# A change to a kernel

A Trainium2 kernel in raw Bass for eight cores. Each change is traced through the code before it is run; then its result is given, and at the end why.

## The inputs

From the reference program:

~~~python
D_MODEL = 1024
BATCH = 4
SEQ = 8192
DEPTH = 1
MIX_WIDTH = D_MODEL
SSD_WIDTH = MIX_WIDTH // 2
SSD_HEAD_DIM = 64
SSD_HEADS = SSD_WIDTH // SSD_HEAD_DIM
SSD_GROUPS = 2
SSD_HEADS_PER_GROUP = SSD_HEADS // SSD_GROUPS
D_STATE = 128
CONV_K = 5
CHUNK = 128
ATTN_WIDTH = MIX_WIDTH - SSD_WIDTH
HEAD_DIM = 64
ATTN_HEADS = ATTN_WIDTH // HEAD_DIM
ATTN_KV_HEADS = 2
Q_PER_KV = ATTN_HEADS // ATTN_KV_HEADS
WINDOW = 128
BLOCK = 128
ROPE_DIMS = HEAD_DIM // 4
ROPE_THETA = 500000.0
D_FF = 2816
N_MOD = 9
EPS = 1e-6
DT_MIN = 0.001
DT_MAX = 0.1
A_MIN = 1.0
A_MAX = 16.0
CONV_DIM = SSD_WIDTH + 2 * SSD_GROUPS * D_STATE
N_DT = 2 * SSD_HEADS
KV_WIDTH = ATTN_KV_HEADS * HEAD_DIM
S_Z = SSD_WIDTH
S_XBC = S_Z + CONV_DIM
S_DT = S_XBC + N_DT
S_Q = S_DT + ATTN_WIDTH
S_K = S_Q + KV_WIDTH
IN_WIDTH = S_K + KV_WIDTH
def setup_inputs(seed: int = 0) -> dict:
    key = jax.random.key(seed)
    ks = jax.random.split(key, 24)
    f32 = jnp.float32
    L = DEPTH
    def nrm(k, shape, s):
        return jax.random.normal(k, shape, f32) * s
    x = nrm(ks[0], (BATCH, SEQ, D_MODEL), 1.0)
    c = nrm(ks[1], (BATCH, D_MODEL), 1.0)
    positions = jnp.tile(jnp.arange(SEQ, dtype=jnp.int32)[None, :], (BATCH, 1))
    w_ada = nrm(ks[2], (L, D_MODEL, N_MOD * D_MODEL), 0.5 * D_MODEL ** -0.5)
    b_ada = nrm(ks[3], (L, N_MOD * D_MODEL), 0.01)
    norm_ffn1 = 1.0 + nrm(ks[4], (L, D_MODEL), 0.01)
    ffn1_wg = nrm(ks[5], (L, D_MODEL, D_FF), D_MODEL ** -0.5)
    ffn1_wu = nrm(ks[6], (L, D_MODEL, D_FF), D_MODEL ** -0.5)
    ffn1_wd = nrm(ks[7], (L, D_FF, D_MODEL), D_FF ** -0.5)
    norm_mix = 1.0 + nrm(ks[8], (L, D_MODEL), 0.01)
    w_in = nrm(ks[9], (L, D_MODEL, IN_WIDTH), D_MODEL ** -0.5)
    conv_w = nrm(ks[10], (L, CONV_K, CONV_DIM), CONV_K ** -0.5)
    conv_b = nrm(ks[11], (L, CONV_DIM), 0.01)
    dt0 = jnp.exp(jax.random.uniform(ks[12], (L, 2, SSD_HEADS), f32, math.log(DT_MIN), math.log(DT_MAX)))
    dt_bias = dt0 + jnp.log(-jnp.expm1(-dt0))
    a_log = jnp.log(jax.random.uniform(ks[13], (L, 2, SSD_HEADS), f32, A_MIN, A_MAX))
    d_skip = 1.0 + nrm(ks[14], (L, SSD_HEADS), 0.01)
    ssd_norm_w = 1.0 + nrm(ks[15], (L, SSD_WIDTH), 0.01)
    q_norm_w = 1.0 + nrm(ks[16], (L, HEAD_DIM), 0.01)
    k_norm_w = 1.0 + nrm(ks[17], (L, HEAD_DIM), 0.01)
    sink_logit = nrm(ks[18], (L, ATTN_HEADS), 0.5)
    w_out = nrm(ks[19], (L, MIX_WIDTH, D_MODEL), MIX_WIDTH ** -0.5)
    norm_ffn2 = 1.0 + nrm(ks[20], (L, D_MODEL), 0.01)
    ffn2_wg = nrm(ks[21], (L, D_MODEL, D_FF), D_MODEL ** -0.5)
    ffn2_wu = nrm(ks[22], (L, D_MODEL, D_FF), D_MODEL ** -0.5)
    ffn2_wd = nrm(ks[23], (L, D_FF, D_MODEL), D_FF ** -0.5)
    return {"x": x, "c": c, "positions": positions, "w_ada": w_ada, "b_ada": b_ada,
            "norm_ffn1": norm_ffn1, "ffn1_wg": ffn1_wg, "ffn1_wu": ffn1_wu, "ffn1_wd": ffn1_wd,
            "norm_mix": norm_mix, "w_in": w_in, "conv_w": conv_w, "conv_b": conv_b,
            "dt_bias": dt_bias, "a_log": a_log, "d_skip": d_skip, "ssd_norm_w": ssd_norm_w,
            "q_norm_w": q_norm_w, "k_norm_w": k_norm_w, "sink_logit": sink_logit, "w_out": w_out,
            "norm_ffn2": norm_ffn2, "ffn2_wg": ffn2_wg, "ffn2_wu": ffn2_wu, "ffn2_wd": ffn2_wd}
~~~

## The kernel

This version passes the check below. Parts that the changes do not touch are left out, as marked.

~~~python
import math
import itertools
import numpy as np
from contextlib import ExitStack
import concourse.bass as bass
import concourse.mybir as mybir
from concourse.bass_utils import run_bass_kernel_spmd
F32 = mybir.dt.float32; BF16 = mybir.dt.bfloat16; I32 = mybir.dt.int32
AF = mybir.ActivationFunctionType; ALU = mybir.AluOpType; AX = mybir.AxisListType
D = 1024; KC = 8; FF = 2816; FC = 22; INW = 2320
EPS = 1e-6
NSMALL = 848
# ... lines 13 to 15 left out
    def __init__(self, sem, step, keys, earlier=None):
        self.sem = sem; self.step = step; self.earlier = earlier
        self.order = list(keys); self.n = 0
# ... lines 19 to 21 left out
    def at(self, key):
        return self.sem, self.value[key]
    def tick(self, key):
        assert self.order[self.n] == key, (self.order[self.n], key)
        assert self.earlier is None or self.earlier.n == len(self.earlier.order)
        self.n += 1
        return self.sem, self.step
# ... lines 29 to 31 left out
    def wait_ge(self, sem, v):
        if self.seen.get(sem.name, 0) < v:
            self.seen[sem.name] = v
            self.e.wait_ge(sem, v)
# ... lines 36 to 54 left out
def build(S, debug=False):
# ... lines 56 to 58 left out
    ext_in = lambda n, sh, dt=F32: nc.dram_tensor(n, sh, dt, kind="ExternalInput").ap()
    scr = lambda n, sh, dt: nc.dram_tensor(n, sh, dt, kind="Internal").ap()
    xT = ext_in("xT", [D, S]); small = ext_in("small", [128, NSMALL]); pos_in = ext_in("pos", [128, NCH], I32)
    w_ada = ext_in("w_ada", [D, 9 * D])
    wg_in = [ext_in("wg1", [D, FF]), ext_in("wg2", [D, FF])]
    wu_in = [ext_in("wu1", [D, FF]), ext_in("wu2", [D, FF])]
    wd_in = [ext_in("wd1", [FF, D]), ext_in("wd2", [FF, D])]
    w_in_d = ext_in("w_in", [D, INW]); w_out_d = ext_in("w_out", [D, D])
    outT = nc.dram_tensor("outT", [D, SH], F32, kind="ExternalOutput").ap()
    wgb = [scr(f"wgb{i}", [11, 128, KC * 256], BF16) for i in range(2)]
    wub = [scr(f"wub{i}", [11, 128, KC * 256], BF16) for i in range(2)]
    wdb = [scr(f"wdb{i}", [8, 128, FC * 128], BF16) for i in range(2)]
    winb = scr("winb", [8, 128, KC * 256], BF16); DGD = scr("DGD", [8, 128, 640], BF16)
# ... lines 72 to 77 left out
    wav = by_kc(w_ada); xTv = by_kc(xT); X1v = by_kc(X1); outv = by_kc(outT); winv = by_kc(w_in_d)
    svg = [w.rearrange("(kc p) (s f) -> s p kc f", p=128, f=256) for w in wg_in]
    svu = [w.rearrange("(kc p) (s f) -> s p kc f", p=128, f=256) for w in wu_in]
    svd = [w.rearrange("(fc p) (m c) -> m p fc c", p=128, c=128) for w in wd_in]
    order = list(range(NT3)) + [F0] + list(range(NT1 - 1, F0, -1))
# ... lines 83 to 89 left out
        T = order[i]
# ... lines 91 to 98 left out
    with es:
        C = lambda n, sh, dt=F32: sbuf(nc, es, n, sh, dt)
        sm = C("sm", [O_SNW])
        ones_bf = C("ones_bf", [128], BF16); ident = C("ident", [128], BF16)
        LEb = C("LEb", [128], BF16); GEb = C("GEb", [128], BF16); GTb = C("GTb", [128], BF16); LTb = C("LTb", [128], BF16)
        LEf = C("LEf", [128]); GEf = C("GEf", [128]); onesf = C("onesf", [128])
        NEGp = C("NEGp", [128], BF16); NEGn = C("NEGn", [128], BF16)
        cosT = C("cosT", [NH + 4, 8]); sinT = C("sinT", [NH + 4, 8])
# ... lines 107 to 128 stand in the diff
        dt0 = T("dt0", [4, 16]); dt1 = T("dt1", [4, 16]); dt2 = T("dt2", [4, 16]); dt3 = T("dt3", [4, 16]); cst = T("cst", [2, 64])
# ... lines 130 to 154 left out
        ps = [t[:, :] for t in pst]; psb = [t[:, :].bitcast(BF16) for t in pst]
        sem = lambda n: es.enter_context(nc.semaphore(n))
        def sig(name, keys, earlier=None):
            return Signal(earlier.sem if earlier else sem(name), 1, keys, earlier)
# ... lines 159 to 173 stand in the diff
        s_sqB = sig("sqB", [(i, k) for i in TI for k in range(2)]); s_ssB = sig("ssB", [(i, k) for i in TI for k in range(2)]); s_rsB = sig("rstdB", TI)
        norms = [("A", 0)] + [n for i in range(NT1 - 1) for n in ([("B", i - 1)] if i else []) + [("A", i + 1)]] + [("B", NT1 - 2), ("B", NT1 - 1)] + [("A", i) for i in range(NT1, NI)]
        scaled = [(k, i, kc) for k, i in norms for kc in range(8)]; nth = {k: n for n, k in enumerate(scaled)}
# ... lines 177 to 184 left out
        s_hist = sig("xpre_edge", range(-1, NT1))
# ... lines 186 to 209 left out
        def conv_range(i, cc):
            if i == NT1: return xe, 0, 0, 256
            if i == 0: return xpre, 0, 128, 384
# ... lines 213 to 218 stand in the diff
            e = q.e
            def bank(key):
                b = 5 + next(turn) % 3
                where[key] = b
                if b in freed: q.wait_ge(*freed[b])
                return b
            def norm_sum(sq, squared, summed, kind, i, k):
                q.wait_ge(*squared.at((i, k)))
                if k == 0 and 4 in freed: q.wait_ge(*freed[4])
                for j in range(4):
# ... lines 229 to 234 stand in the diff
                if is_far(i):
# ... lines 236 to 241 left out
                m.then_inc(*s_kv.tick((i, k))); freed[b] = s_kve.at((i, k))
            def xproj(i, cc):
# ... lines 244 to 247 left out
                m.then_inc(*s_xp.tick((i, cc))); freed[b] = s_xe.at((i, cc))
# ... lines 249 to 315 left out
            def pre(i):
                q_at = {17: 0, 21: 1, 25: 2, 29: 3}; z_at = {15: 0, 19: 1, 23: 2, 27: 3}
                for s in range(38):
                    if s == 0: norm_sum(sqB, s_sqB, s_ssB, "B", i, 1)
                    if s == 5:
                        kv(i, 0)
                        if not is_far(i): kv(i, 1)
                    if s == 6 and not is_far(i): kv(i, 2); kv(i, 3)
                    if 7 <= s < 7 + nblk(i): xproj(i, s - 7)
                    if 9 <= s < 9 + nblk(i): conv(i, s - 9)
                    if s == 11: dt_sums(i)
                    if s == 13 and not is_far(i): k_tr(i)
                    if is_own(i):
                        if s - 4 in q_at: q_tr(i, q_at[s - 4])
                        if s in z_at: zq(i, z_at[s], 4, s_z, s_sz)
                        if s in q_at: zq(i, q_at[s], 6, s_q, s_qe)
                    for n, (c, j) in enumerate(chunks(i)):
                        b = 18 + 5 * n
                        if s == b: transposes(i, c, j)
                        if c < NH:
                            if s == b: cb(i, c, j)
                            if s == b + 1: seg(c, 0); seg(c, 1)
                            if s == b + 3: y(c, j)
                            if s == b + 4: state(c, xwf, s_sf, "sf", s_hf.at(c))
                        if s == b + 4: state(c, xwb, s_sb, "sb", s_sbt.at(c) if c < NH + 3 else s_hbf.at(c))
                    yield
# ... lines 342 to 367 left out
            def y_tr(n):
# ... lines 369 to 371 left out
                m.then_inc(*s_yt3.tick(n)); freed[k] = s_ym.at(n)
            def out(i, m):
# ... lines 374 to 376 left out
                o.then_inc(*s_om.tick((i, m))); freed[k] = s_x2.at((i, m))
            def post(i):
                n0 = 3 + 4 * (i - NT1)
                for s in range(38):
                    for j in range(4):
# ... lines 382 to 384 left out
                            yb(n); score(n, 0)
# ... lines 386 to 404 stand in the diff
                    for _ in itertools.chain(pre(LASTF), end(), post(NT1)): pass
                side = pre(i - 1) if 0 < i < NT1 else post(i + 1) if NT1 <= i < NI - 1 else iter(())
                q.wait_ge(*s_un.at(("A", i, 7)))
                for s in range(11):
# ... lines 409 to 432 stand in the diff
                        o.then_inc(*s_d.tick((i, m, k)))
                        if k == 0 and i + 1 < NT1 and m in (1, 3): norm_sum(sqA, s_sqA, s_ssA, "A", i + 1, m // 2)
                        if k == 0 and i < NT1 and m == 6: norm_sum(sqB, s_sqB, s_ssB, "B", i, 0)
                        next(side, None)
        def act_program(q):
            e = q.e
            e_free = []
            def square(i, k, sq, xs_, signal):
                e.activation(out=sq, in_=xa[i % 2][:, 4 * k:4 * k + 4, :], func=AF.Square).then_inc(*signal.tick((i, k)))
# ... lines 442 to 445 left out
            def root(kind, i, summed, signal):
# ... lines 447 to 449 left out
                e.activation(out=rstd, in_=ps[4][:, 0:512], func=AF.Ln, scale=1.0 / D, bias=epsv).then_inc(*q.own()); q.sync()
# ... lines 451 to 490 left out
            def taps(w):
                e.dma_start(out=DG[w % 2], in_=DGD[cq[w][1]].rearrange("p (k n) -> p k n", n=128)).then_inc(*s_dg[w % 2].tick(cq[w]))
            def slab(w):
                i, k = WR[w]
                s = {0: 2, 1: 3, 2: 4, 3: 5, 4: 0, 5: 1, 6: 6, 7: 7}[k]
                e.dma_start(out=wr[w % 2], in_=winb[s].rearrange("p (kc n) -> p kc n", n=256)).then_inc(*s_wr[w % 2].tick(WR[w]))
# ... lines 497 to 537 left out
            def pre(i):
# ... lines 539 to 584 left out
            def ymT_out(i, n):
# ... lines 586 to 588 left out
                e.activation(out=ymT[:, :, cols], in_=psb[where["ytr", n]][:, 0:1024].rearrange("p (a b) -> p a b", b=128), func=AF.Copy).then_inc(*s_ym.tick(n))
            def post(i):
                n0 = 3 + 4 * (i - NT1)
                for s in range(38):
                    for j in range(4):
                        n = n0 + j
                        if s == 6 * j:
                            if j > 0: ymT_out(i, n - 1)
# ... lines 597 to 633 stand in the diff
                        if m == 0: q.wait_ge(*s_xl[(i + 1) % 2].at((i + 1, 3)))
# ... lines 635 to 642 left out
        def dve_program(q):
            e = q.e
            def step(i):
                i.then_inc(*q.own()); q.sync()
            def scale(kind, i, which, u, kcs):
                for kc in kcs:
                    n = nth[kind, i, kc]
                    q.wait_ge(*s_nt.at((kind, i, kc)))
                    e.tensor_scalar(out=u[:, kc, :], in0=nt[n % 2], scalar1=Am[:, which * 8 + kc:which * 8 + kc + 1], scalar2=Bm(which, kc), op0=ALU.mult, op1=ALU.add).then_inc(*s_un.tick((kind, i, kc)))
# ... lines 652 to 745 left out
            def pre(i):
                q_at = {17: 0, 21: 1, 25: 2, 29: 3}; z_at = {15: 0, 19: 1, 23: 2, 27: 3}
                for s in range(38):
                    if 2 <= s < 6:
                        if s == 2 and i > 0: q.wait_ge(*(s_q.at((i - 1, 3)) if is_own(i - 1) else s_xp.at((i - 1, nblk(i - 1) - 1))))
                        scale("B", i, 1, u2, (2 * s - 4, 2 * s - 3))
                    if s == 6: dt_neg(i)
                    if s == 8: dt_sum(i)
                    if not is_far(i):
                        if s == 9: q.wait_ge(*s_kve.at((i, 3))); rms(kf, kss, s_kvr, i)
                        if s == 11: k_rope(i)
                    if 9 <= s < 9 + nblk(i): gate_conv(i, s - 9)
                    if s == 12: w_diff(i)
                    if s == 13: tables(i)
                    if is_own(i):
                        if s in z_at: z_gate(i, z_at[s])
                        if s - 1 in q_at: k = q_at[s - 1]; q.wait_ge(*s_qe.at((i, k))); rms(qf, qss, s_qv, (i, k))
                        if s - 2 in q_at: q_rope(i, q_at[s - 2])
                    for n, (c, j) in enumerate(chunks(i)):
                        b = 18 + 5 * n
                        if c < NH:
                            if s == b: cb_mask(c)
                            if s == b + 1: decay(c, 0)
                            if s == b + 2: decay(c, 1)
                            if s == b + 3: y_sum(c)
                            if s == b + 4: hf_next(c)
                        elif c > NH + 2 and s == b + 4: hb_next(c)
                    yield
# ... lines 774 to 796 left out
            def resid(i, m):
                q.wait_ge(*s_xl[i % 2].at((i, 3))); q.wait_ge(*s_om.at((i, m)))
                e.scalar_tensor_tensor(out=xa[i % 2][:, m, :], in0=ps[where["om", i, m]][:, 0:512], scalar=Gm[:, 8 + m:9 + m], in1=xa[i % 2][:, m, :], op0=ALU.mult, op1=ALU.add).then_inc(*s_x2.tick((i, m)))
            def post(i):
                n0 = 3 + 4 * (i - NT1)
                for s in range(38):
                    for j in range(4):
                        n = n0 + j
                        if s == 6 * j + 1: y_add(n)
# ... lines 806 to 814 stand in the diff
                step(e.tensor_scalar(out=mf, in0=dif, scalar1=0.0, scalar2=None, op0=op)); step(e.tensor_copy(out=mb, in_=mf))
# ... lines 816 to 822 left out
            for j, (dst, shift) in enumerate(((kf1, 0.0), (kf2, math.pi / 2))):
# ... lines 824 to 827 left out
                e.tensor_scalar(out=dst, in0=dst, scalar1=3.1415925, scalar2=-3.1415925, op0=ALU.min, op1=ALU.max).then_inc(*s_kfr.tick(j))
# ... lines 829 to 835 left out
            e.tensor_copy(out=cvsb, in_=cvs).then_inc(*s_cvsb.tick(0))
# ... lines 837 to 839 left out
            step(e.tensor_scalar(out=dsk2, in0=sm[:, O_DSK:O_DSK + 8], scalar1=0.5, scalar2=None, op0=ALU.mult))
            step(e.tensor_scalar(out=cb2, in0=sm[:, O_CB:O_CB + 8], scalar1=0.5, scalar2=None, op0=ALU.mult))
# ... lines 842 to 859 stand in the diff
                    for _ in pre(LASTF): pass
                    for _ in end(): pass
# ... lines 862 to 880 stand in the diff
            def step(i):
                i.then_inc(*q.own()); q.sync()
            def by_rstd(kind, i, r, kcs):
                q.wait_ge(*(s_rsA if kind == "A" else s_rsB).at(i))
                for kc in kcs:
                    n = nth[kind, i, kc]
                    if n > 1: q.wait_ge(*s_un.at(scaled[n - 2]))
                    e.tensor_tensor(out=nt[n % 2], in0=xa[i % 2][:, kc, :], in1=r, op=ALU.mult).then_inc(*s_nt.tick((kind, i, kc)))
            def edge(i):
                q.wait_ge(*s_cv.at((i, nblk(i) - 1)))
                if i < NT3:
                    e.tensor_copy(out=xpre[:, :, 0:130], in_=xpre[:, :, 512:642]).then_inc(*s_hist.tick(i))
                elif i == NT3:
# ... lines 894 to 896 left out
                    e.memset(xpre[:, :, 512:514], 0.0).then_inc(*s_hist.tick(i))
# ... lines 898 to 925 left out
            def pre(i):
                q_at = {17: 0, 21: 1, 25: 2, 29: 3}
                for s in range(38):
                    if 2 <= s < 6: by_rstd("B", i, rstd, (2 * s - 4, 2 * s - 3))
                    if not is_far(i):
                        if s == 10: head_rstd(kss, s_kvr, i, s_kr)
                        if s == 14: eb_table(i)
                    if s == 9 + nblk(i): edge(i)
                    if is_own(i) and s - 1 in q_at: head_rstd(qss, s_qv, (i, q_at[s - 1]), s_qr)
                    for n, (c, j) in enumerate(chunks(i)):
                        b = 18 + 5 * n
                        if s == b - 1 and c < NH: q.wait_ge(*s_tab.at(i)); decay_in(c)
                        if s == b + 1: q.wait_ge(*s_tab.at(i)); weighted(c)
                    yield
# ... lines 940 to 945 left out
            def carry(n):
# ... lines 947 to 951 left out
                e.tensor_tensor(out=hb, in0=hb2, in1=sbl[p], op=ALU.add).then_inc(*s_hb.tick(n)); q.wait_ge(*s_hb.at(n))
            def y_rstd(n):
# ... lines 954 to 956 left out
                e.tensor_tensor(out=gss[:, 1:2], in0=gss[:, 1:2], in1=nhalf, op=ALU.pow).then_inc(*s_gr.tick(n)); q.wait_ge(*s_gr.at(n))
            def post(i):
                n0 = 3 + 4 * (i - NT1)
                for s in range(38):
                    for j in range(4):
# ... lines 962 to 965 left out
# ... lines 966 to 991 stand in the diff
# ... lines 992 to 994 left out
# ... lines 995 to 1002 stand in the diff
                        elif k is not None: cast_down(1, k - 11)
# ... lines 1004 to 1008 left out
        def sp_program(q):
# ... lines 1010 to 1014 left out
            def load_x(i, k):
                src = xTv if i < NT1 else X1v
                if i >= NT1: o = order.index(tile_of[i]); q.wait_ge(*s_xo[o % 2].at((o, 3)))
                e.dma_start(out=xa[i % 2][:, part(k), :], in_=src[:, part(k), tokens(i)]).then_inc(*s_xl[i % 2].tick((i, k)))
            def store_x(i, k):
# ... lines 1020 to 1025 stand in the diff
                for s in range(38):
                    if not is_far(i):
                        if s == 7:
                            q.wait_ge(*s_kve.at((i, 3)))
                            n = 4 if is_own(i) else 1
                            e.dma_start(out=VES[c0 + 1:c0 + 1 + n].rearrange("c p n -> p c n"), in_=vx[:, 0:n, :]).then_inc(*s_veo.tick(i))
# ... lines 1032 to 1069 left out
            def post(i):
# ... lines 1071 to 1086 stand in the diff
                    q.wait_ge(*s_hbf.at(NH + 3)); q.wait_ge(*s_hfb.at(NH - 1)); q.wait_ge(*s_veo.at(NT3)); q.wait_ge(*s_kto.at(NT3)); q.wait_ge(*s_ebo.at(NT3))
# ... lines 1088 to 1102 stand in the diff
                        if is_own(i - 1) or i > NT1: q.wait_ge(*s_xo[(i - 1) % 2].at((i - 1, 3)))
                        load_x(i + 1, s - 5)
                    next(beside, None); next(beside, None)
                for m in range(8):
# ... lines 1107 to 1113 stand in the diff
            for p in range(2): q.wait_ge(*s_xo[p].at(s_xo[p].order[-1]))
# ... lines 1115 to 1195 left out
~~~

## The check

Each version is built for the chip and then run in the instruction-level simulator with its race detector on. The run must end, and the outputs must be finite and agree with the reference within bounds. A version can fail by a data race, a semaphore race, a deadlock, NaN or inf, wrong values, a read of memory that it has not written, or a refusal by the build. The simulator fills memory that was never written with NaN and refuses most reads of bytes that still belong to an earlier tile.

## Change 1, to the kernel above

~~~diff
--- before.py
+++ after.py
@@ -107,22 +107,23 @@
         a_neg = C("a_neg", [16]); esink = C("esink", [8]); qw8 = C("qw8", [64]); dsk2 = C("dsk2", [8]); cb2 = C("cb2", [8])
         MKF = C("MKF", [128]); MKB = C("MKB", [128])
         hb = C("hb", [512]); hbb = C("hbb", [512], BF16)
-        modv = C("modv", [72]); Am = C("Am", [24]); Gm = C("Gm", [24]); nhalf = C("nhalf", [1]); epsv = C("epsv", [1])
+        modv = C("modv", [72]); Am = C("Am", [24]); Gm = C("Gm", [24]); nhalf = C("nhalf", [1]); cvsb = C("cvsb", [8], BF16); epsv = C("epsv", [1]); mark = C("mark", [1])
         Bm = lambda i, kc: modv[:, (3 * i) * 8 + kc:(3 * i) * 8 + kc + 1]
+        xa = [C(f"xa{i}", [KC, 512]) for i in range(2)]
+        sqA = C("sqA", [4, 512], BF16); sqB = C("sqB", [4, 512], BF16); u1 = C("u1", [KC, 512], BF16); h1 = C("h1", [FC, 512], BF16)
+        rstd = C("rstd", [512]); th = [C(f"th{i}", [512]) for i in range(2)]; nt = [C(f"nt{i}", [512]) for i in range(2)]
+        wg = [C(f"wgs{i}", [KC, 256], BF16) for i in range(2)]; wu = [C(f"wus{i}", [KC, 256], BF16) for i in range(2)]
+        wd = [C(f"wds{i}", [11, 128], BF16) for i in range(3)]
         e0 = ExitStack(); T = lambda n, sh, dt=F32: sbuf(nc, e0, n, sh, dt)
         dif = T("dif", [128]); GTf = T("GTf", [128]); LTf = T("LTf", [128]); identf = T("identf", [128])
         posi = T("posi", [NCH], I32); posf = T("posf", [NCH]); invf = T("invf", [8])
         ang = T("ang", [NH + 4, 8]); kf1 = T("kf1", [NH + 4, 8]); kf2 = T("kf2", [NH + 4, 8]); ki = T("ki", [NH + 4, 8], I32)
-        cvs = T("cvs", [8]); cvsb = T("cvsb", [8], BF16); DGs = T("DGs", [8, 5, 128], BF16); zt = T("zt", [256], BF16)
-        wab = [T(f"wab{i}", [KC, 1024]) for i in range(2)]; wbb = [T(f"wbb{i}", [KC, 1024], BF16) for i in range(2)]
+        cvs = T("cvs", [8]); DGs = T("DGs", [8, 5, 128], BF16); zt = T("zt", [256], BF16)
+        wab = [T(f"wab{i}", [KC, 256]) for i in range(3)]; wbb = [T(f"wbb{i}", [KC, 256], BF16) for i in range(2)]
+        w32 = [T(f"w32_{i}", [2048]) for i in range(4)]
         e0.close()
-        xa = [C(f"xa{i}", [KC, 512]) for i in range(2)]
-        sqA = C("sqA", [4, 512], BF16); u1 = C("u1", [KC, 512], BF16); h1 = C("h1", [FC, 512], BF16)
-        rstd = C("rstd", [512]); th = [C(f"th{i}", [512]) for i in range(2)]; nt = [C(f"nt{i}", [512]) for i in range(2)]
-        wg = [C(f"wgs{i}", [KC, 256], BF16) for i in range(2)]; wu = [C(f"wus{i}", [KC, 256], BF16) for i in range(2)]
-        wd = [C(f"wds{i}", [11, 128], BF16) for i in range(3)]
         e1 = ExitStack(); T = lambda n, sh, dt=F32: sbuf(nc, e1, n, sh, dt)
-        sqB = T("sqB", [4, 512], BF16); u2 = T("u2", [KC, 512], BF16)
+        u2 = T("u2", [KC, 512], BF16)
         wkv = T("wkv", [KC, 272], BF16); wr = [T(f"wr{i}", [KC, 256], BF16) for i in range(2)]; DG = [T(f"DG{i}", [5, 128], BF16) for i in range(2)]
         xpre = T("xpre", [8, 642], BF16); xe = T("xe", [6, 260], BF16); xc = T("xc", [8, 512], BF16)
         ct = T("ct", [512]); cv = T("cv", [512])
@@ -159,15 +160,17 @@
         dsig = lambda n, keys: Signal(sem(n), 16, keys)
         s_sm = dsig("sm_in", [0]); s_pos = dsig("pos_in", [0]); s_iota = sig("iota", [0]); s_kfr = sig("angle", [0, 1]); s_tab0 = sig("sincos", [0, 1])
         s_exps = sig("exps", [0, 1, 2]); s_cvsb = sig("cvsb", [0]); s_dgs = sig("taps", [0]); s_dgo = dsig("taps_out", [0]); s_zpo = dsig("zero_out", [0, 1])
-        s_wab = [dsig(f"wab_in{i}", range(i, 9, 2)) for i in range(2)]
-        s_wcd = sig("wada_cast_dve", range(9)); s_wca = sig("wada_cast_act", range(9)); s_mod = sig("mod_mm", range(9)); s_pre = sig("prepared", [0])
-        s_cg = dsig("gate_cast", range(22)); s_cu = dsig("up_cast", range(22)); s_cd = dsig("down_cast", range(16)); s_cw = dsig("win_cast", range(8)); s_wkv = dsig("kv_weights", [0])
+        s_wab = [dsig(f"wab_in{p}", range(p, 20, 3)) for p in range(3)]; s_wal = [dsig(f"wab_late{p}", range(20 + p, 36, 2)) for p in range(2)]
+        s_wcd = sig("wada_cast_dve", range(0, 36, 2)); s_wca = sig("wada_cast_act", range(1, 36, 2)); s_mod = sig("mod_mm", range(36)); s_mv = sig("mod_vec", range(4)); s_pre = sig("prepared", [0])
+        s_w32 = [dsig(f"w32_in{p}", range(p, 38, 4)) for p in range(4)]; s_32g = sig("gate_cast32", range(11)); s_32u = sig("up_cast32", range(11)); s_32d = sig("down_cast32", range(16))
+        s_guo = [dsig(f"gate_up_out{p}", [(s, k) for s in range(p, 11, 2) for k in range(2)]) for p in range(2)]; s_sd = [dsig(f"down_out{p}", range(p, 16, 3)) for p in range(3)]
+        s_cg = dsig("gate_cast", range(11, 22)); s_cu = dsig("up_cast", range(11, 22)); s_cd = dsig("down_cast", range(8, 16)); s_cw = dsig("win_cast", range(8)); s_wkv = dsig("kv_weights", [0])
         IT = range(NI)
         up = [(i, f) for i in IT for f in range(FC)]
         s_xl = [dsig(f"x_in{p}", [(i, k) for i in range(p, NI, 2) for k in range(4)]) for p in range(2)]
         s_xo = [dsig(f"x_out{p}", [(i, k) for i in range(p, NI, 2) if is_own(i) or i >= NT1 for k in range(4)]) for p in range(2)]
-        s_wg = [dsig(f"wg_in{p}", range(p, NI * 11, 2)) for p in range(2)]; s_wu = [dsig(f"wu_in{p}", range(p, NI * 11, 2)) for p in range(2)]
-        s_wd = [dsig(f"wd_in{p}", range(p, NI * 16, 3)) for p in range(3)]
+        s_wg = [dsig(f"wg_in{p}", range(11 + (p + 1) % 2, NI * 11, 2)) for p in range(2)]; s_wu = [dsig(f"wu_in{p}", range(11 + (p + 1) % 2, NI * 11, 2)) for p in range(2)]
+        s_wd = [dsig(f"wd_in{p}", [w for w in range(16, NI * 16) if w % 3 == p]) for p in range(3)]
         s_g = sig("gate_mm", up); s_u = sig("up_mm", up); s_th = sig("tanh", up); s_sg = sig("silu", up); s_h = sig("hidden", up)
         s_d = sig("down_mm", [(i, m, k) for i in IT for m in range(8) for k in range(2)]); s_x = sig("x_new", [(i, m) for i in IT for m in range(8)])
         s_sqA = sig("sqA", [(i, k) for i in IT for k in range(2)]); s_ssA = sig("ssA", [(i, k) for i in IT for k in range(2)]); s_rsA = sig("rstdA", IT)
@@ -213,6 +216,14 @@
             if is_own(i): return xpre, 0, 0, 512
             if i == NT3: return xpre, 0, 0, 512 if cc < 6 else 128
             return xpre, 126, 0, 384 if order[i] == NT1 - 1 else 512
+        h32 = h1.rearrange("p f n -> p (f n)").bitcast(F32)
+        def ada(k):
+            if k < 20: return wab[k % 3], wbb[k % 2]
+            o = (k % 2) * 2048
+            by = lambda a: a[:, o:o + 2048].rearrange("p (kc n) -> p kc n", n=256)
+            return by(h32), by(u1.rearrange("p kc n -> p (kc n)"))
+        ada_bank = lambda k: 7 if k < 8 else 6 if k < 12 else 5 if k < 20 else 0
+        ada_ready = lambda k: (s_wab[k % 3] if k < 20 else s_wal[k % 2]).at(k)
         q_cols = lambda ap: ap.rearrange("p (c h d) -> p c h d", h=4, d=64)
         half_of = lambda i: slice(4 * (order[i] % 2), 4 * (order[i] % 2) + 4)
         def pe_program(q):
@@ -229,6 +240,13 @@
                     m = e.matmul(ps[4][:, 0:512], ones_bf, sq[:, j, :], start=k == 0 and j == 0, stop=k == 1 and j == 3)
                 m.then_inc(*summed.tick((i, k)))
                 freed[4] = (s_rsA if kind == "A" else s_rsB).at(i)
+            def modulate(k):
+                w = ada(k)[1]; b = ada_bank(k)
+                q.wait_ge(*(s_wca if k % 2 else s_wcd).at(k))
+                for j in range(2):
+                    for kc in range(KC):
+                        m = e.matmul(ps[b][:, 2 * k + j:2 * k + j + 1], w[:, kc, j * 128:(j + 1) * 128], cvsb[:, kc:kc + 1], start=kc == 0, stop=kc == KC - 1)
+                m.then_inc(*s_mod.tick(k))
             def kv(i, k):
                 q.wait_ge(*s_wkv.at(0)); q.wait_ge(*s_un.at(("B", i, 7)))
                 b = bank(("kv", i, k))
@@ -386,19 +404,15 @@
                         if s == 6 * j + 1: score(n, 1)
                         if s == 6 * j + 2: score(n, 2)
                         if s == 6 * j + 4: pv(n, 0); pv(n, 1)
+                    if i == NT1 and 2 <= s < 18: modulate(18 + s)
                     if s == 25: y_tr(n0 + 3)
                     if 26 <= s < 30: out(i, 2 * s - 52); out(i, 2 * s - 51)
                     if s == 30: norm_sum(sqA, s_sqA, s_ssA, "A", i, 0)
                     if s == 32: norm_sum(sqA, s_sqA, s_ssA, "A", i, 1)
                     yield
+            freed[5] = s_mv.at(2); freed[6] = s_mv.at(1); freed[7] = s_mv.at(0)
             q.wait_ge(*s_cvsb.at(0))
-            for blk in range(9):
-                q.wait_ge(*s_wcd.at(blk)); q.wait_ge(*s_wca.at(blk))
-                for j in range(8):
-                    for kc in range(KC):
-                        m = e.matmul(ps[0][:, blk * 8 + j:blk * 8 + j + 1], wbb[blk % 2][:, kc, j * 128:(j + 1) * 128], cvsb[:, kc:kc + 1], start=kc == 0, stop=kc == KC - 1)
-                m.then_inc(*s_mod.tick(blk))
-            q.wait_ge(*s_pre.at(0))
+            for k in range(8): modulate(k)
             norm_sum(sqA, s_sqA, s_ssA, "A", 0, 0); norm_sum(sqA, s_sqA, s_ssA, "A", 0, 1)
             for i in IT:
                 if i == NT1:
@@ -409,24 +423,29 @@
                     w = i * 11 + s
                     for j in range(2):
                         f = 2 * s + j; k = i * FC + f; b = (f % 2) * 2
-                        q.wait_ge(*s_wg[w % 2].at(w))
+                        if i > 0: q.wait_ge(*s_wg[w % 2].at(w))
+                        else: q.wait_ge(*s_32g.at(s))
+                        if i == NT1 and f == 0: q.wait_ge(*s_mv.at(3))
                         if f > 1: q.wait_ge(*s_h.at((i, f - 2)))
                         elif i > 0: q.wait_ge(*s_x.at((i - 1, 4 + b)))
                         for kc in range(KC):
                             m = e.matmul(ps[b][:, 0:512], wg[w % 2][:, kc, j * 128:(j + 1) * 128], u1[:, kc, :], start=kc == 0, stop=kc == KC - 1)
                         m.then_inc(*s_g.tick((i, f)))
-                        q.wait_ge(*s_wu[w % 2].at(w))
+                        if i > 0: q.wait_ge(*s_wu[w % 2].at(w))
+                        else: q.wait_ge(*s_32u.at(s))
                         if f < 2 and i > 0: q.wait_ge(*s_x.at((i - 1, 5 + b)))
                         for kc in range(KC):
                             m = e.matmul(ps[b + 1][:, 0:512], wu[w % 2][:, kc, j * 128:(j + 1) * 128], u1[:, kc, :], start=kc == 0, stop=kc == KC - 1)
                         m.then_inc(*s_u.tick((i, f)))
+                        if i == 0 and 3 <= f < 15: modulate(5 + f)
                         next(side, None)
                 for m in range(8):
                     if m < 4: q.wait_ge(*s_h.at((i, 20 + m // 2)))
                     else: q.wait_ge(*s_x.at((i, m - 4)))
                     for k in range(2):
                         w = (i * 8 + m) * 2 + k
-                        q.wait_ge(*s_wd[w % 3].at(w))
+                        if i > 0: q.wait_ge(*s_wd[w % 3].at(w))
+                        else: q.wait_ge(*s_32d.at(w))
                         if m == 0 and k == 1: q.wait_ge(*s_h.at((i, 21)))
                         for f in range(11):
                             o = e.matmul(ps[m % 4][:, 0:512], wd[w % 3][:, f, :], h1[:, 11 * k + f, :], start=k + f == 0, stop=k == 1 and f == 10)
@@ -597,37 +616,48 @@
                             prob(n, 0)
                         if s == 6 * j + 1: prob(n, 1); hb_copy(n)
                         if s == 6 * j + 2: prob(n, 2); y_square(n)
+                    if i == NT1 and 1 <= s < 17 and s % 2 == 0: ada_cast(19 + s)
                     if s == 25: ymT_out(i, n0 + 3)
                     if s == 28: q.wait_ge(*s_x2.at((i, 3))); squareA(i, 0)
                     if s == 30: q.wait_ge(*s_x2.at((i, 7))); squareA(i, 1)
                     if s == 32: root("A", i, s_ssA, s_rsA)
                     yield
+            def ada_cast(k):
+                src, dst = ada(k)
+                q.wait_ge(*ada_ready(k))
+                if k % 20 > 1: q.wait_ge(*s_mod.at(k - 2))
+                e.activation(out=dst, in_=src, func=AF.Copy).then_inc(*s_wca.tick(k))
+            def cast32(s):
+                q.wait_ge(*s_w32[2 * s % 4].at(2 * s))
+                if s > 1: q.wait_ge(*s_u.at((0, 2 * s - 3))); q.wait_ge(*s_guo[s % 2].at((s - 2, 1)))
+                e.activation(out=wg[s % 2], in_=w32[2 * s % 4].rearrange("p (kc n) -> p kc n", n=256), func=AF.Copy).then_inc(*s_32g.tick(s))
             q.wait_ge(*s_kfr.at(0)); e.activation(out=sinT, in_=kf1, func=AF.Sin).then_inc(*s_tab0.tick(0))
             q.wait_ge(*s_kfr.at(1)); e.activation(out=cosT, in_=kf2, func=AF.Sin).then_inc(*s_tab0.tick(1))
             q.wait_ge(*s_sm.at(0))
             e.activation(out=cvs, in_=sm[:, O_C:O_C + 8], func=AF.Silu).then_inc(*s_exps.tick(0))
             e.activation(out=a_neg, in_=sm[:, O_ALOG:O_ALOG + 16], func=AF.Exp).then_inc(*s_exps.tick(1))
             e.activation(out=esink, in_=sm[:, O_SINK:O_SINK + 8], func=AF.Exp).then_inc(*s_exps.tick(2))
-            for blk in range(9):
-                q.wait_ge(*s_wab[blk % 2].at(blk))
-                if blk > 1: q.wait_ge(*s_mod.at(blk - 2))
-                e.activation(out=wbb[blk % 2][:, 4:8, :], in_=wab[blk % 2][:, 4:8, :], func=AF.Copy).then_inc(*s_wca.tick(blk))
+            for k in range(1, 8, 2): ada_cast(k)
             q.wait_ge(*s_pre.at(0))
+            cast32(0)
             q.wait_ge(*s_xl[0].at((0, 3))); squareA(0, 0); squareA(0, 1); root("A", 0, s_ssA, s_rsA)
-            q.wait_ge(*s_cw.at(7)); q.wait_ge(*s_dgo.at(0))
-            slab(0); slab(1); taps(0); taps(1)
             for i in IT:
                 if i == NT1:
                     for _ in pre(LASTF): pass
                     for _ in end(): pass
                     hb_copy(2)
                     for _ in post(NT1): pass
+                if i == 1:
+                    q.wait_ge(*s_32d.at(15)); q.wait_ge(*s_32u.at(10)); q.wait_ge(*s_cw.at(7)); q.wait_ge(*s_dgo.at(0))
+                    slab(0); slab(1); taps(0); taps(1)
                 side = pre(i - 1) if 0 < i < NT1 else post(i + 1) if NT1 <= i < NI - 1 else iter(())
                 for f in range(FC):
                     q.wait_ge(*s_g.at((i, f)))
                     n = i * FC + f
                     if n > 1: q.wait_ge(*s_h.at(up[n - 2]))
                     e.activation(out=th[f % 2], in_=ps[(f % 2) * 2][:, 0:512], func=AF.Tanh, scale=0.5).then_inc(*s_th.tick((i, f)))
+                    if i == 0 and f % 2 == 0 and f < 20: cast32(f // 2 + 1)
+                    if i == 0 and 2 <= f < 14 and f % 2: ada_cast(6 + f)
                     next(side, None)
                 for m in range(8):
                     if i + 1 < NT1 and m in (0, 2):
@@ -806,9 +836,30 @@
                         if s == 6 * j + 4: y_norm(n)
                         if s == 6 * j + 4: attn(n, 0)
                         if s == 6 * j + 5: attn(n, 1)
+                    if i == NT1 and 1 <= s < 17 and s % 2: ada_cast(19 + s)
+                    if i == NT1 and s == 19: mod_vec(3, 5, 9)
                     if 26 <= s < 30: resid(i, 2 * s - 52); resid(i, 2 * s - 51)
+                    if s == 33 and i == NT1: q.wait_ge(*s_mod.at(35))
                     if 33 <= s < 37: scale("A", i, 2, u1, (2 * s - 66, 2 * s - 65))
                     yield
+            def ada_cast(k):
+                src, dst = ada(k)
+                q.wait_ge(*ada_ready(k))
+                if k % 20 > 1: q.wait_ge(*s_mod.at(k - 2))
+                e.tensor_copy(out=dst, in_=src).then_inc(*s_wcd.tick(k))
+            def mod_vec(n, b0, b1):
+                r = slice(8 * b0, 8 * b1)
+                q.wait_ge(*s_mod.at(4 * b1 - 1))
+                step(e.tensor_tensor(out=modv[:, r], in0=ps[ada_bank(4 * b0)][:, r], in1=sm[:, O_BADA + 8 * b0:O_BADA + 8 * b1], op=ALU.add))
+                for blk in range(b0, b1):
+                    i = blk // 3; v = modv[:, 8 * blk:8 * blk + 8]
+                    if blk % 3 == 1: step(e.scalar_tensor_tensor(out=Am[:, i * 8:(i + 1) * 8], in0=v, scalar=1.0, in1=sm[:, O_GAIN + i * 8:O_GAIN + (i + 1) * 8], op0=ALU.add, op1=ALU.mult))
+                    if blk % 3 == 2: step(e.tensor_scalar(out=Gm[:, i * 8:(i + 1) * 8], in0=v, scalar1=1.0, scalar2=1.0 if i == 1 else 0.25, op0=ALU.add, op1=ALU.mult))
+                e.memset(mark, 0.0).then_inc(*s_mv.tick(n)); q.wait_ge(*s_mv.at(n))
+            def cast32(w):
+                q.wait_ge(*s_w32[(22 + w) % 4].at(22 + w))
+                if w > 2: q.wait_ge(*s_d.at((0, (w - 3) // 2, (w - 3) % 2))); q.wait_ge(*s_sd[w % 3].at(w - 3))
+                e.tensor_copy(out=wd[w % 3], in_=w32[(22 + w) % 4][:, 0:1408].rearrange("p (f c) -> p f c", c=128)).then_inc(*s_32d.tick(w))
             q.wait_ge(*s_iota.at(0))
             step(e.memset(onesf, 1.0)); step(e.tensor_copy(out=ones_bf, in_=onesf)); step(e.memset(nhalf, -0.5)); step(e.memset(epsv, EPS)); step(e.memset(zt, 0.0))
             for mf, mb, op in ((LEf, LEb, ALU.is_ge), (GEf, GEb, ALU.is_le), (GTf, GTb, ALU.is_lt), (LTf, LTb, ALU.is_gt)):
@@ -842,18 +893,9 @@
             for mk, tri, k in ((MKF, LTf, 0), (MKB, GTf, 1)):
                 step(e.scalar_tensor_tensor(out=mk, in0=identf, scalar=sm[:, O_FLAG + k:O_FLAG + k + 1], in1=tri, op0=ALU.mult, op1=ALU.add))
                 step(e.tensor_scalar(out=mk, in0=mk, scalar1=0.25, scalar2=None, op0=ALU.mult))
-            for blk in range(9):
-                q.wait_ge(*s_wab[blk % 2].at(blk))
-                if blk > 1: q.wait_ge(*s_mod.at(blk - 2))
-                e.tensor_copy(out=wbb[blk % 2][:, 0:4, :], in_=wab[blk % 2][:, 0:4, :]).then_inc(*s_wcd.tick(blk))
-            q.wait_ge(*s_mod.at(8)); q.wait_ge(*s_tab0.at(1)); q.wait_ge(*s_dgo.at(0)); q.wait_ge(*s_zpo.at(1))
-            step(e.tensor_tensor(out=modv, in0=ps[0][:, 0:72], in1=sm[:, O_BADA:O_BADA + 72], op=ALU.add))
-            for i in range(3):
-                step(e.scalar_tensor_tensor(out=Am[:, i * 8:(i + 1) * 8], in0=modv[:, (3 * i + 1) * 8:(3 * i + 2) * 8], scalar=1.0, in1=sm[:, O_GAIN + i * 8:O_GAIN + (i + 1) * 8], op0=ALU.add, op1=ALU.mult))
-                step(e.tensor_scalar(out=Gm[:, i * 8:(i + 1) * 8], in0=modv[:, (3 * i + 2) * 8:(3 * i + 3) * 8], scalar1=1.0, scalar2=1.0 if i == 1 else 0.25, op0=ALU.add, op1=ALU.mult))
+            for k in range(0, 8, 2): ada_cast(k)
+            mod_vec(0, 0, 2)
             e.memset(hb, 0.0).then_inc(*s_pre.tick(0))
-            q.wait_ge(*s_pre.at(0))
-            step(e.memset(hf, 0.0)); step(e.memset(hfb, 0.0))
             scale("A", 0, 0, u1, range(8))
             for i in IT:
                 if i == NT1:
@@ -862,19 +904,27 @@
                     for _ in post(NT1): pass
                 side = pre(i - 1) if 0 < i < NT1 else post(i + 1) if NT1 <= i < NI - 1 else iter(())
                 which = 0 if i < NT1 else 2
+                if i == 1: q.wait_ge(*s_32g.at(10)); q.wait_ge(*s_32u.at(10)); q.wait_ge(*s_dgo.at(0)); q.wait_ge(*s_zpo.at(1)); step(e.memset(hf, 0.0)); step(e.memset(hfb, 0.0))
                 for f in range(FC):
                     b = (f % 2) * 2
                     q.wait_ge(*s_th.at((i, f)))
                     e.scalar_tensor_tensor(out=th[f % 2], in0=th[f % 2], scalar=1.0, in1=ps[b][:, 0:512], op0=ALU.add, op1=ALU.mult).then_inc(*s_sg.tick((i, f)))
                     q.wait_ge(*s_sg.at((i, f))); q.wait_ge(*s_u.at((i, f)))
                     e.tensor_tensor(out=h1[:, f, :], in0=ps[b + 1][:, 0:512], in1=th[f % 2], op=ALU.mult).then_inc(*s_h.tick((i, f)))
+                    if i == 0:
+                        if 2 <= f < 14 and f % 2 == 0: ada_cast(6 + f)
+                        if f == 7: mod_vec(1, 2, 3)
+                        if f == 16: mod_vec(2, 3, 5)
+                        if f >= 20: cast32(f - 20)
                     next(side, None)
                 for m in range(8):
                     if i + 1 < NT1:
                         if m >= 4: scale("A", i + 1, 0, u1, (2 * m - 8, 2 * m - 7))
+                    if i == 0 and m > 0: cast32(2 * m + 1)
                     next(side, None)
                     q.wait_ge(*s_d.at((i, m, 1)))
                     e.scalar_tensor_tensor(out=xa[i % 2][:, m, :], in0=ps[m % 4][:, 0:512], scalar=Gm[:, which * 8 + m:which * 8 + m + 1], in1=xa[i % 2][:, m, :], op0=ALU.mult, op1=ALU.add).then_inc(*s_x.tick((i, m)))
+                    if i == 0 and m < 7: cast32(2 * m + 2)
                     next(side, None)
         def pool_program(q):
             e = q.e
@@ -966,26 +1016,25 @@
                         if s == 6 * j + 3: y_rstd(n)
                     if 33 <= s < 37: by_rstd("A", i, rstd, (2 * s - 66, 2 * s - 65))
                     yield
+            def cast32(s):
+                L = 2 * s + 1
+                q.wait_ge(*s_w32[L % 4].at(L))
+                if s > 1: q.wait_ge(*s_u.at((0, 2 * s - 3))); q.wait_ge(*s_guo[s % 2].at((s - 2, 1)))
+                e.tensor_copy(out=wu[s % 2], in_=w32[L % 4].rearrange("p (kc n) -> p kc n", n=256)).then_inc(*s_32u.tick(s))
             e.iota(dif, pattern=[[1, 128]], base=0, channel_multiplier=-1, allow_small_or_imprecise_dtypes=True).then_inc(*s_iota.tick(0))
             def cast_up(l, s):
                 e.dma_start(out=wgb[l][s].rearrange("p (kc f) -> p kc f", f=256), in_=svg[l][s]).then_inc(*s_cg.tick(l * 11 + s))
                 e.dma_start(out=wub[l][s].rearrange("p (kc f) -> p kc f", f=256), in_=svu[l][s]).then_inc(*s_cu.tick(l * 11 + s))
             def cast_down(l, m):
                 e.dma_start(out=wdb[l][m].rearrange("p (fc c) -> p fc c", c=128), in_=svd[l][m]).then_inc(*s_cd.tick(l * 8 + m))
-            for s in range(11): cast_up(0, s)
-            for m in range(8): cast_down(0, m)
             q.wait_ge(*s_dgs.at(0))
             e.dma_start(out=DGD.rearrange("c p n -> p c n"), in_=DGs.rearrange("p c k n -> p c (k n)")).then_inc(*s_dgo.tick(0))
             e.dma_start(out=KTS[0], in_=zt[:, 0:128]).then_inc(*s_zpo.tick(0))
             e.dma_start(out=VES[0], in_=zt[:, 0:130]).then_inc(*s_zpo.tick(1))
-            for s in range(8):
-                e.dma_start(out=winb[s].rearrange("p (kc n) -> p kc n", n=256), in_=winv[:, :, s * 256:(s + 1) * 256]).then_inc(*s_cw.tick(s))
             q.wait_ge(*s_pre.at(0))
-            e.dma_start(out=wkv, in_=winv[:, :, 2048:2320]).then_inc(*s_wkv.tick(0))
-            step(e.memset(vx, 1.0))
-            e.memset(xpre[:, :, 128:130], 0.0).then_inc(*s_hist.tick(-1))
+            cast32(0)
             by_rstd("A", 0, rstd, range(8))
-            second = iter(range(19)); per = -(-19 // NT1)
+            second = iter(range(19)); per = -(-19 // (NT1 - 1))
             for i in IT:
                 if i == NT1:
                     for _ in pre(LASTF): pass
@@ -995,8 +1044,16 @@
                     for n in range(3): carry(n)
                     for _ in post(NT1): pass
                 side = pre(i - 1) if 0 < i < NT1 else post(i + 1) if NT1 <= i < NI - 1 else iter(())
-                for f in range(FC): next(side, None)
-                if i < NT1:
+                if i == 1:
+                    q.wait_ge(*s_32d.at(15)); q.wait_ge(*s_32g.at(10)); q.wait_ge(*s_zpo.at(1))
+                    e.dma_start(out=wkv, in_=winv[:, :, 2048:2320]).then_inc(*s_wkv.tick(0))
+                    step(e.memset(vx, 1.0))
+                    e.memset(xpre[:, :, 128:130], 0.0).then_inc(*s_hist.tick(-1))
+                for f in range(FC):
+                    if i == 0 and f % 2 == 0 and f < 20: cast32(f // 2 + 1)
+                    if i == 0 and 8 <= f < 16: e.dma_start(out=winb[f - 8].rearrange("p (kc n) -> p kc n", n=256), in_=winv[:, :, (f - 8) * 256:(f - 7) * 256]).then_inc(*s_cw.tick(f - 8))
+                    next(side, None)
+                if 0 < i < NT1:
                     for _ in range(per):
                         k = next(second, None)
                         if k is not None and k < 11: cast_up(1, k)
@@ -1020,6 +1077,27 @@
                 q.wait_ge(*s_x.at((i, 7)))
                 dst = X1v if i < NT1 else outv
                 e.dma_start(out=dst[:, part(k), tokens(i)], in_=xa[i % 2][:, part(k), :]).then_inc(*s_xo[i % 2].tick((i, k)))
+            def ada_load(k):
+                if k < 20: ring, p = s_wab[k % 3], k - 3
+                else: ring, p = s_wal[k % 2], k - 2
+                if p >= (0 if k < 20 else 20): q.wait_ge(*(s_wca if p % 2 else s_wcd).at(p))
+                e.dma_start(out=ada(k)[0], in_=wav[:, :, k * 256:(k + 1) * 256]).then_inc(*ring.tick(k))
+            def load32(L):
+                if L > 3:
+                    v = L - 4
+                    q.wait_ge(*(s_32d.at(v - 22) if v > 21 else s_32u.at(v // 2) if v % 2 else s_32g.at(v // 2)))
+                if L < 22:
+                    src = (svu if L % 2 else svg)[0][L // 2]
+                    e.dma_start(out=w32[L % 4].rearrange("p (kc n) -> p kc n", n=256), in_=src).then_inc(*s_w32[L % 4].tick(L))
+                else:
+                    w = L - 22
+                    e.dma_start(out=w32[L % 4][:, 0:1408].rearrange("p (f c) -> p f c", c=128), in_=svd[0][w // 2][:, 11 * (w % 2):11 * (w % 2) + 11, :]).then_inc(*s_w32[L % 4].tick(L))
+            def store_up(s):
+                q.wait_ge(*s_32g.at(s)); e.dma_start(out=wgb[0][s].rearrange("p (kc f) -> p kc f", f=256), in_=wg[s % 2]).then_inc(*s_guo[s % 2].tick((s, 0)))
+                q.wait_ge(*s_32u.at(s)); e.dma_start(out=wub[0][s].rearrange("p (kc f) -> p kc f", f=256), in_=wu[s % 2]).then_inc(*s_guo[s % 2].tick((s, 1)))
+            def store_down(w):
+                q.wait_ge(*s_32d.at(w))
+                e.dma_start(out=wdb[0][w // 2].rearrange("p (fc c) -> p fc c", c=128)[:, 11 * (w % 2):11 * (w % 2) + 11, :], in_=wd[w % 3]).then_inc(*s_sd[w % 3].tick(w))
             def pre(i):
                 q_at = {17: 0, 21: 1, 25: 2, 29: 3}; z_at = {15: 0, 19: 1, 23: 2, 27: 3}
                 c0 = 4 * order[i]
@@ -1071,16 +1149,28 @@
                 n0 = 3 + 4 * (i - NT1)
                 for s in range(38):
                     if s % 6 == 0 and s < 24 and n0 + s // 6 + 1 < NH + 3: chunk(n0 + s // 6 + 1)
+                    if i == NT1 and 2 <= s < 16: ada_load(20 + s)
                     yield
             e.dma_start(out=sm, in_=small[:, 0:O_SNW]).then_inc(*s_sm.tick(0))
             e.dma_start(out=posi, in_=pos_in).then_inc(*s_pos.tick(0))
-            for blk in range(9):
-                if blk > 1: q.wait_ge(*s_wcd.at(blk - 2)); q.wait_ge(*s_wca.at(blk - 2))
-                e.dma_start(out=wab[blk % 2], in_=wav[:, :, blk * 1024:(blk + 1) * 1024]).then_inc(*s_wab[blk % 2].tick(blk))
-            q.wait_ge(*s_pre.at(0))
-            for k in range(4): load_x(0, k)
-            beside = itertools.chain(range(38 + 6), *[pre(i) for i in range(NT1)])
-            for i in IT:
+            for k in range(8):
+                ada_load(k)
+                if k == 2:
+                    for j in range(4): load_x(0, j)
+            for s in range(11):
+                load32(2 * s); load32(2 * s + 1)
+                if s > 1: store_up(s - 2)
+                if 2 <= s < 8: ada_load(4 + 2 * s); ada_load(5 + 2 * s)
+                if 6 <= s < 10: load_x(1, s - 6)
+            for w in range(16):
+                load32(22 + w)
+                if w < 2: store_up(9 + w)
+                if w > 3: store_down(w - 4)
+            for w in range(12, 16): store_down(w)
+            beside = itertools.chain(range(6), *[pre(i) for i in range(NT1)])
+            for p in range(2): q.wait_ge(*s_guo[p].at(s_guo[p].order[-1]))
+            for p in range(3): q.wait_ge(*s_sd[p].at(s_sd[p].order[-1]))
+            for i in range(1, NI):
                 l = 0 if i < NT1 else 1
                 if i == NT1:
                     for _ in beside: pass
@@ -1088,15 +1178,16 @@
                     q.wait_ge(*s_qto.at(OQ[-1])); q.wait_ge(*s_szo.at(OQ[-1])); q.wait_ge(*s_ypo.at(NH - 1)); q.wait_ge(*s_sbo.at(NH + 2)); q.wait_ge(*s_cto.at(NH - 1))
                     e.dma_start(out=snw, in_=small[:, O_SNW:O_SNW + 512]).then_inc(*s_snw.tick(0))
                     for n in range(4): chunk(n)
+                    q.wait_ge(*s_d.at((NT1 - 1, 7, 1)))
+                    ada_load(20); ada_load(21)
                     for _ in post(NT1): pass
                     beside = itertools.chain(*[post(k) for k in range(NT1 + 1, NI)])
                 for s in range(11):
                     w = i * 11 + s
                     if w > 1: v = w - 2; q.wait_ge(*s_u.at((v // 11, (v % 11) * 2 + 1)))
-                    q.wait_ge(*s_cg.at(l * 11 + s)); q.wait_ge(*s_cu.at(l * 11 + s))
+                    if l: q.wait_ge(*s_cg.at(l * 11 + s)); q.wait_ge(*s_cu.at(l * 11 + s))
                     e.dma_start(out=wg[w % 2], in_=wgb[l][s].rearrange("p (kc f) -> p kc f", f=256)).then_inc(*s_wg[w % 2].tick(w))
                     e.dma_start(out=wu[w % 2], in_=wub[l][s].rearrange("p (kc f) -> p kc f", f=256)).then_inc(*s_wu[w % 2].tick(w))
-                    if i == 0 and s < 4: load_x(1, s)
                     if i > 0 and (is_own(i - 1) or i > NT1) and s in (2, 3): store_x(i - 1, 2 * s - 4); store_x(i - 1, 2 * s - 3)
                     if 0 < i < NI - 1 and 5 <= s < 9:
                         if i <= NT1: q.wait_ge(*s_nt.at(("B", i - 1, 7)))
@@ -1107,7 +1198,7 @@
                     for k in range(2):
                         w = (i * 8 + m) * 2 + k
                         if w > 2: v = w - 3; q.wait_ge(*s_d.at((v // 16, v % 16 // 2, v % 2)))
-                        if k == 0: q.wait_ge(*s_cd.at(l * 8 + m))
+                        if k == 0 and l: q.wait_ge(*s_cd.at(l * 8 + m))
                         e.dma_start(out=wd[w % 3], in_=wdb[l][m].rearrange("p (fc c) -> p fc c", c=128)[:, 11 * k:11 * k + 11, :]).then_inc(*s_wd[w % 3].tick(w))
                         next(beside, None)
             for k in range(4): store_x(NI - 1, k)
~~~

### Trace

1. The hunks, in order.
 - SBUF: `cvsb` and `mark` become permanent; `xa`, `sqA`, `sqB`, `u1`, `h1`, `rstd`, `th`, `nt`, `wg`, `wu`, `wd` move before the `e0` setup stack; `wab` becomes 3 slots of [8,256] fp32, `wbb` 2 of bf16, and `w32` 4 of [2048] fp32. `e1` now overlays `e0` directly.
 - Signals: the `w_ada` work becomes 36 blocks of 256 columns (`s_wab`, `s_wal`, `s_wcd`, `s_wca`, `s_mod`, `s_mv`); layer 0 FFN weights are cast on chip (`s_w32`, `s_32g/u/d`) and stored (`s_guo`, `s_sd`).
 - Helpers `ada`, `ada_bank`, `ada_ready`.
 - PE: `modulate` in banks 7, 6, 5, 0.
 - ACT, DVE, Pool: `ada_cast`, `cast32`, `mod_vec`.
 - SP: `ada_load`, `load32`, stores, and an outer loop from 1.

2. Space. The old peak was the larger of constants + e0 and constants + xa group + e1. Old e0 held `wab` 2×32 KiB and `wbb` 2×16 KiB. The e1 total rises by `cvsb` and `mark` (about 20 bytes before padding), because `sqB` only changes stack. New e0 holds wab 24 KiB + wbb 8 KiB + w32 32 KiB = 64 KiB, DGs 10 KiB, and small tables. The e1 list is partly left out, so the total cannot be formed; growth there is small.

3. Overlay of e0 by e1. First e1 writers are at i == 1. ACT waits `s_32d.at(15)`, `s_32u.at(10)`, `s_cw.at(7)`, `s_dgo`; ACT itself issued `s_32g`. DVE waits `s_32g.at(10)`, `s_32u.at(10)`, `s_dgo`, `s_zpo`; it issued `s_32d` itself. Pool waits `s_32d.at(15)`, `s_32g.at(10)`, `s_zpo.at(1)`; its `cast32` calls are its own.
 Could `wbb` still be read? PE reads `wbb` through `modulate(19)`, and DVE's `mod_vec(2,3,5)` waits `s_mod.at(19)` at f == 16 before cast32(0..15). So `s_32d.at(15)` covers it for ACT and Pool. `wab` casts through 19 precede those. `dif`, `cvs`, `ang` precede on DVE; the `sinT` reads of kf1 are ACT's own. DVE at i == 1 no longer waits `s_tab0`, but `s_32g` comes after ACT's Sin. The DGS and zt DMA waits exist for DVE; Pool has no `s_dgo` wait.
 Is Pool's `wkv` DMA ordered after the DMA from `DGs`? Queue order is not completion order. The stores use `s_dgo` for DGs and `s_zpo` for zt. Pool waits only `s_zpo`, yet `wkv`, `vx` and `xpre` may overlay DGs. Bytes are needed.

4. Offsets in e0, in the declared order, bytes per partition: dif, GTf, LTf, identf = 4×512 = 2048; posi, posf = NCH×4 each; invf 32; ang, kf1, kf2, ki = (NH+4)×32 each; cvs 32; DGs 10240; zt 512; wab 24576; wbb 8192; w32 32768.
 In e1: u2 8192; wkv 8×272×2 = 4352, thus 8192–12544; wr 2×4096, to 20736; DG 2×1280, to 23296; xpre 8×642×2 = 10272, to 33568.
 NH is in a left-out line. Each core has 8 cores over 4 batches, so 4096 tokens, 32 chunks: NH = 32 is the likely value, giving (36)×32 = 1152 each, 4608 in all. NCH near 36 or more gives about 144 to 272 each. DGs then starts near 2048+300+32+4608+32 ≈ 7000 and ends near 17300. `wkv` at 8192–12544 falls inside DGs.

5. So does another wait of Pool cover the DGD store? The store is issued by Pool itself with `.then_inc(*s_dgo.tick(0))`. Before `wkv`, Pool waits `s_32d.at(15)` (DVE), `s_32g.at(10)` (ACT), `s_zpo.at(1)`. The DVE wait on `s_dgo` comes at i == 1, after all its `cast32`, so `s_32d.at(15)` does not carry it. ACT's `s_dgo` wait is at i == 1 too, after `s_32g.at(10)`. SP's printed start waits on neither.
 In the old code, DVE waited `s_dgo.at(0)` and `s_zpo.at(1)` before `s_pre`, and Pool waited `s_pre` before `wkv`, so the edge was present. Now `s_pre` follows only `mod_vec(0, 0, 2)`.
 Could `s_zpo.at(1)` (value 32) imply it? The Trainium skill's DMA page says that two DMAs through one engine are not ordered by queue, but that a semaphore increment is a strongly ordered write landing after every earlier write from that SDMA engine.

6. Testing that: the DGD store's 128-partition source and the zt stores' 128-partition sources both spray over 16 engines, and on SWDGE all 16 post increments. A zt completion on each engine then follows that engine's earlier descriptors, which were read before. As described for the chip, full `s_zpo` implies DGs read on each engine if the split is the same. DGD's destination view is rearranged "c p n -> p c n", so its outer dim is 128; KTS[0] and VES[0] have outer dims left out, though `zt` sources are [128,...]. Whether the race detector counts same-queue DMAs on Pool as ordered is not stated. The author waits `s_dgo` for ACT and DVE; DVE has `s_zpo` beside it, ACT does not. Pool having only `s_zpo` may lean on queue order, or be chance. This stays an open suspicion.

7. PE banks at i = 0. `modulate(0..7)` in bank 7, 8–11 in bank 6, 12–19 in bank 5. `mod_vec(0,0,2)` reads columns 0:16 of bank 7 after `s_mod.at(7)`; blocks k write columns 2k, 2k+1, so block blk covers k = 4blk..4blk+3. `mod_vec(1,2,3)` needs k = 11, bank 6; `mod_vec(2,3,5)` k = 19, bank 5. `freed` for 5, 6, 7 gives s_mv 2, 1, 0 to later users. Late: k 20–35, bank 0, columns 40:72; read by `mod_vec(3,5,9)`, waiting `s_mod.at(35)`. PE waits `s_mv.at(3)` at i == NT1, f == 0. Bank 0's last reader was DVE's x update m = 4 of tile NT1−1; DVE casts k = 20 after that on its queue, and modulate(20) waits it. Closed.

8. DVE at f = 7: `mod_vec(1)` waits `s_mod.at(11)`. PE calls modulate(5+f): k = 11 at f = 6, needing ACT `ada_cast(11)` at f = 5. At f = 16, k = 19 comes at PE f = 14, from ACT f = 13. PE at f needs `s_h(f-2)` only. modulate(8) at f = 3 needs DVE f = 2. All forward-consistent.

9. SP against loads. s = 2: load32(4), needing 32g(0); store_up(0); ada_load(8), waiting cast k = 5; s = 7: ada_load(18), (19), waiting casts 15, 16, where DVE 16 is at f = 10. load32 at s = 8 needs 32g(6), at ACT f = 10, whose wait is `s_u` f = 9 and `s_guo` of store 4, issued at s = 6. At s = 7 the wait on cast 16 needs PE through modulate(14) at f = 9, hence slab 4, loaded L = 8, 9 at s = 4. Fine. cast32(6) needs store 4 at s = 6; fine. load32(22+w): w = 0 waits 32g(9), needing store 7 at s = 9; fine. w = 2 waits 32g(10), needing store 8 at s = 10; fine. Down: cast32(3) needs store 0, issued at w = 4; load w = 4 waits cast 0. cast w needs `s_d` of w−3. DVE m = 0 has issued 0, 1; before x(0) it needs d(0,0,1), w = 1. Then cast32(2), then m = 1: cast32(3), waiting d(0,0,0). PE m = 1 uses w 2, 3. Closed.

10. Late `w_ada`: u1 and h32 halves. SP waits s_d(NT1−1,7,1) before loading h1; h1 has 22528 bytes, two fp32 halves use 16384. u1 halves of 2048 bf16 hold [8,256]; scale for tile NT1 to u1 comes at s = 33 after `s_mod.at(35)`. ada_load(20+s) for s = 2..15 gives 22..35; casts at 20..35 alternate ACT even s (k odd) and DVE odd s. modulate 18+s, s = 2..17 gives 20..35. The first write to u1, by ACT k = 21, follows ada_load after s_d, so u1 reads are over. `mod_vec(3)` at s = 19, before `resid` uses Gm 8: Gm 1 is block 5, computed there. B-norm needs Am, Bm of index 1, blocks 3, 4: in mod_vec(2). Closed.

11. Other moved users. `modv` written in pieces: Gm 0 comes from block 2, before x at m = 0. by_rstd("A",0) on Pool is preceded by cast32(0). xa loads start freely, memory permanent. load_x(1) is unguarded, xa[1] new. SP's `beside` skips 38 fewer steps, matching tile 0's 11×2+16. Signal keys: `s_wd` w = 16.., `s_wg` parity 11 → p = 1 starts at 11, p = 0 at 12. Consistent. `cast_up(1,…)` per = ceil(19/(NT1−1)) finishes. KTS/VES zero stores remain.

12. Weighing. The riskiest place is Pool's `wkv` DMA and its missing `s_dgo` edge over `DGs`; it is closed if the two later zero stores on the same Pool queue, with the strongly ordered increment, imply it. Everything else closes on a printed line. The old edge ran through `s_pre`, and this change cuts it while ACT and DVE keep theirs explicitly. The forecast leans narrowly to a pass, with a data race on the DGs bytes the one likely failure.

Verdict before the run: it passes the check (chance of passing: 56 in 100).

### Result

The version passed the check. It also gave the right result on a Trainium2 chip.

## Why change 1 passed

A near version deadlocked:

~~~text
DeadlockException: Deadlock detected!
simulate(): machine quiescent with 5 timeline(s) still parked — deadlock:
  Core 0: SP waits for ACT, ACT waits for SP.
  Core 0: SP is stuck at I-38024 (EventSemaphore, just before kernel.py:1084): wada_cast_act (Sem116) is 4 and must be >= 5. ACT I-23695 (Activation, kernel.py:629) would add 1, but comes 7 instructions after I-23688, where ACT is stuck; 13 more instructions would add to it.
[cut]
~~~

From that version to this one:

~~~diff
--- before.py
+++ after.py
@@ -1160,6 +1160,6 @@
             for s in range(11):
                 load32(2 * s); load32(2 * s + 1)
-                if s < 6: ada_load(8 + 2 * s); ada_load(9 + 2 * s)
                 if s > 1: store_up(s - 2)
+                if 2 <= s < 8: ada_load(4 + 2 * s); ada_load(5 + 2 * s)
                 if 6 <= s < 10: load_x(1, s - 6)
             for w in range(16):
~~~

The riskiest place is the SP order in the loop over `s`. ACT's `cast32(2)` reuses `wg[0]`, so it waits `s_guo[0].at((0, 1))`, which only `store_up(0)` supplies. ACT runs it at f = 2, before `ada_cast(9)` at f = 3. On SP, `ada_load(12)` refills `wab[0]` and waits for cast 9: the keys of `s_wca` are 1, 3, 5, 7, 9, so count 5.

The near version ran `ada_load(8 + 2 * s)` ahead of the store. At s = 2 that is `ada_load(12)`, before `store_up(0)`. SP then waits for ACT's cast 9, and ACT waits for SP's store. The message shows SP at `wada_cast_act` 4, needing 5, with ACT parked 7 instructions before the adder. ACT's wait is not named, but the printed code puts the `s_guo` wait in `cast32(2)` exactly 7 instructions before cast 9: the copy, the waits on `s_g` and `s_h`, the Tanh, the waits on `s_wab` and `s_mod`, then the cast itself.

This version issues `store_up(s - 2)` first, and moves `ada_load(12)` to s = 4, after stores 0 to 2. The later trips also go forward: `ada_load(18)` at s = 7 waits for cast 15 at ACT f = 9, behind `cast32(5)`, whose store 3 went out at s = 5. Whether the reorder alone would do was not run. The rule comes from the code: an in-order engine must issue what frees a slot before it waits on work that needs that slot.

The trace in hindsight. The forecast was right. Step 9 decided it: it walks SP's loads and stores against the casts. Step 12 instead ranked the `wkv` DMA over `DGs` as riskiest.

Step 8, "needs `s_h(f-2)` only", is false: PE at i = 0 also waits `s_32g.at(s)` and `s_32u.at(s)`. Step 9, "hence slab 4", stops short: DVE f = 10 waits tanh 10, so slab 5, L = 10, 11 at s = 5. Step 10, "first write to u1, by ACT k = 21", is unsupported: DVE's k = 20 at s = 1 writes u1 too, one step earlier in the schedule, and no printed wait orders the two.

Step 4's NH is a guess; step 7's last reader of bank 0 rests on left-out lines, so step 12's "Everything else closes on a printed line" claims too much. The simulator reported no race for step 6's doubt; the Trainium skill's DMA page supports the order through strongly ordered increments.

To carry over. When one in-order queue both refills staging buffers and issues the stores that free others, follow each refill's wait to the engine that satisfies it, and check that no earlier wait on that engine needs, directly or through other engines, something the queue has not yet issued.
